# A change to a kernel

A Trainium2 kernel in raw Bass. Each change is traced through the code before it is run; then its result is given, and at the end why.

## The inputs

From the reference program:

~~~python
D_MODEL = 1024
BATCH = 1
SEQ = 512
DEPTH = 2
GRID_W = 64
N_MEM = 256
EPS = 1e-6
POOL_WIDTH = D_MODEL // 2
POOL_GROUPS = 4
POOL_GROUP_W = POOL_WIDTH // POOL_GROUPS
POOL_WINDOWS = (2, 4, 8, 16)
MLA_HEADS = 8
MLA_NOPE = 64
MLA_ROPE = 32
MLA_V = 64
MLA_QK = MLA_NOPE + MLA_ROPE
Q_LORA = D_MODEL // 4
KV_LORA = D_MODEL // 8
ROPE_THETA = 10000.0
Q_BLOCK = 128
W_IN_EVEN = POOL_WIDTH + Q_LORA + KV_LORA + MLA_ROPE
MIX_EVEN = POOL_WIDTH + MLA_HEADS * MLA_V
NA_HEADS = 16
NA_HEAD_DIM = 64
NA_KH = 8
NA_KW = 16
NA_WIDTH = NA_HEADS * NA_HEAD_DIM
MEM_HEADS = 4
MEM_HEAD_DIM = D_MODEL // MEM_HEADS
D_FF = 4 * D_MODEL
CTX_LEN = 256
N_RET_HEADS = 4
RET_HEAD_DIM = 128
N_GLA_HEADS = 4
GLA_KEY_DIM = 64
GLA_VAL_DIM = 128
GLA_GATE_RANK = 16
GLA_GATE_NORM = 16.0
D_FF_2 = 4 * D_MODEL
CHUNK = 64
ROPE_BASE = 10000.0
LN2 = 0.6931471805599453
RET_W = N_RET_HEADS * RET_HEAD_DIM
GLA_K = N_GLA_HEADS * GLA_KEY_DIM
GLA_V = N_GLA_HEADS * GLA_VAL_DIM
MIX_W = RET_W + GLA_V
def setup_inputs(seed=0):
    out = dict(first_inputs(seed))
    for name, value in second_inputs(seed + 1).items():
        if name != "x":
            out[name + "_2"] = value
    return out
def setup_inputs(seed=0):
    import zlib
    import numpy as np
    out = dict(_drawn_inputs(seed))
    spreads = {}
    factors = {'mix_norm_g': 4.163,
     'xattn_norm_g': 8.0,
     'mem_q_g': 8.0,
     'mem_tok_norm_g': 8.0,
     'mem_k_g': 8.0,
     'pool_scale': 4.696,
     'q_lora_g': 8.0,
     'kv_lora_g': 8.0,
     'mla_q_g': 8.0,
     'mla_k_g': 8.0,
     'na_q_g': 8.0,
     'na_k_g': 8.0,
     'na_rpb': 7.082,
     'ctx_2': 2.776,
     'norm1_g_2': 8.0,
     'gla_gate_b_2': 8.0,
     'gla_norm_g_2': 28.604,
     'norm2_g_2': 8.0,
     'final_g_2': 7.203}
    for name, (base, spread) in spreads.items():
        noise = np.random.default_rng([zlib.crc32(name.encode()), seed]).standard_normal(out[name].shape)
        drawn = base * np.exp(spread * noise) if base else spread * noise
        out[name] = jnp.asarray(drawn.astype(out[name].dtype))
    for name, factor in factors.items():
        out[name] = (out[name] * factor).astype(out[name].dtype)
    return out
~~~

## The kernel

This version passes the check below. Parts that the changes do not touch are left out, as marked.

~~~python
from contextlib import ExitStack
import concourse.bass as bass
import numpy as np
from concourse import mybir
F = mybir.dt.float32
R = mybir.dt.float32r
ALU = mybir.AluOpType
ACT = mybir.ActivationFunctionType
AX = mybir.AxisListType.X
EPS = 1e-6
S, C, D = 512, 256, 1024
NEG = -1.0e30
XR = 1408
XOFF = 640
VECS = [("mix_g0", 8), ("mix_g1", 8), ("xat_g0", 8), ("xat_g1", 8), ("ff_g0", 8), ("ff_g1", 8),
        ("mq_g0", 2), ("mq_g1", 2), ("mt_g", 8), ("mk_g", 2), ("pool_s", 4), ("ql_g", 2), ("kvl_g", 1),
        ("mlaq_g", 1), ("mlak_g", 1), ("naq_g", 1), ("nak_g", 1), ("n1_g0", 8), ("n1_g1", 8),
        ("n2_g0", 8), ("n2_g1", 8), ("gla_g0", 1), ("gla_g1", 1), ("fin_g", 8), ("decay", 16),
        ("ada_b0", 48), ("ada_b1", 48), ("cvec", 16)]
VOFF, VN = {}, 0
for _n, _w in VECS:
    VOFF[_n] = VN
    VN += _w
CSTS = [("ident", 128), ("ones", 128), ("blk64", 128), ("perm2d", 128), ("perm96", 128),
        ("LE", 128), ("GE", 128), ("GT", 128), ("LT", 128), ("namask", 64)]
COFF, CN = {}, 0
# ... lines 27 to 29 left out
class Engine:
    def __init__(self, sem):
        self.sem, self.n, self.queue, self.seen = sem, 0, [], {}
    def wait(self, *tokens):
        for t in tokens:
            if t is None:
                continue
            if isinstance(t, list):
                self.wait(*t)
                continue
            sem, value = t
            if self.seen.get(id(sem), 0) < value:
                self.seen[id(sem)] = value
                self.queue.append((None, sem, value))
    def __call__(self, fn, *tokens, inc=True):
        self.wait(*tokens)
        self.queue.append((fn, self.sem if inc else None, 1))
        if inc:
            self.n += 1
            return (self.sem, self.n)
        return None
    def last(self):
        return (self.sem, self.n)
    def emit(self, eng):
        for fn, sem, value in self.queue:
            if fn is None:
                eng.wait_ge(sem, value)
            else:
                ins = fn(eng)
                if sem is not None:
                    ins.then_inc(sem, value)
class Loader(Engine):
    def __init__(self):
        super().__init__(None)
        self.count = {}
    def load(self, sem, dst, src, *tokens):
        self.wait(*tokens)
        self.queue.append((lambda e, d=dst, s=src: e.dma_start(d, s), sem, 16))
        self.count[id(sem)] = self.count.get(id(sem), 0) + 16
        return (sem, self.count[id(sem)])
class Ring:
    def __init__(self, bufs):
        self.bufs, self.free, self.i = bufs, [[] for _ in bufs], -1
    def next(self):
        self.i = (self.i + 1) % len(self.bufs)
        return self.i, self.bufs[self.i], self.free[self.i]
def rows(ap):
    return ap.rearrange("(k p) n -> p k n", p=128)
MARKS = []
NPE = [0]
def program(nc, A, out):
    def mark(n):
        MARKS.append((n, sum(1 for q in pe.queue if q[0] is not None)))
    ctx = ExitStack()
    def sem(name):
        return ctx.enter_context(nc.semaphore(name))
    s_pe, s_act, s_dve = sem("s_pe"), sem("s_act"), sem("s_dve")
# ... lines 87 to 96 left out
    def place(shape, dt=F, offset=None):
        names[0] += 1
        n = int(np.prod(shape[1:])) * 4
        if offset is None:
            offset, at[0] = at[0], at[0] + (n + 31) // 32 * 32
        assert offset + n <= end, (shape, offset, n, end)
        return nc.alloc_sbuf_tensor_at(f"t{names[0]}", shape, dt, offset=offset)
    class Area:
        def __init__(self, base):
            self.at = base
        def __call__(self, shape, dt=F):
            t = place(shape, dt, self.at)
            self.at += (int(np.prod(shape[1:])) * 4 + 31) // 32 * 32
            return t
    X = place([128, 8, S])
    Y = place([128, 4096])
    CX = Y[:, 0:2048].rearrange("p (k t) -> p k t", k=8)
    memK = Y[:, 0:2048].rearrange("p (k t) -> p k t", k=8)
    memV = Y[:, 2048:4096].rearrange("p (i n) -> p i n", i=2)
    STG = [place([128, 2048]) for _ in range(2)]
    HL = [place([128, 2, 2048], R) for _ in range(2)]
    CST = place([128, CN])
    VEC = place([128, VN])
    MOD = [place([128, 48, 2]) for _ in range(2)]
    GM = place([128, 4, 8])
    SC = place([128, 16, 2])
    SIL = place([128, 8, 2])
    LG = place([128, 48])
    SQ = Ring([place([128, S]) for _ in range(2)])
    RS = Ring([place([128, S]) for _ in range(2)])
    TMP = Ring([place([128, S]) for _ in range(2)])
    ST4 = Ring([place([128, 4]) for _ in range(8)])
    DYN = at[0]
    HRoff = DYN
    HR = place([128, 2, 8, S + C], R, DYN)
# ... lines 132 to 134 left out
    P = [ctx.enter_context(nc.psum_tensor(f"ps{i}", [128, 512], F)) for i in range(8)]
    bf = [[] for _ in range(8)]
    def cst(name, rows_=128, cols=None):
        o = COFF[name]
        w = dict(CSTS)[name] if cols is None else cols
        return CST[0:rows_, o:o + w]
    def vec(name, i=0, n=1, rows_=128):
        o = VOFF[name] + i
        return VEC[0:rows_, o:o + n]
    cur = {"HR": HR}
    def barrier(*engines):
        every = [e.last() for e in (pe, act, dve) if e.n]
        for e in engines or (pe, act, dve, sp, pl):
            e.wait(*every)
    misc = {}
    groups = [0]
    def load(dst, src, *tokens, s=None, new=False):
        if new:
            groups[0] += 1
            misc["group"] = sem(f"s_load{groups[0]}")
        return sp.load(misc["group"] if s is None else s, dst, src, *tokens)
    plan = []
    def p_cols(name, w, c0s):
        for c0 in c0s:
            plan.append((rows(w)[:, :, c0:c0 + 256], 8, 256))
    def p_ff(w1, w2):
        def one(lst):
            for b in lst:
                plan.append(b)
        def f1(j):
            one([(rows(w1)[:, :, 512 * j + 256 * b:512 * j + 256 * b + 256], 8, 256) for b in range(2)])
        def f2(j):
            one([(rows(w2)[:, 4 * j:4 * j + 4, 512 * b:512 * b + 512], 4, 512) for b in range(2)])
# ... lines 168 to 190 left out
        def __init__(self):
            self.dmas, self.convs, self.takes = 0, 0, 0
            self.held = None
            self.landed, self.freed, self.ready = {}, {}, {}
            self.done = {}
# ... lines 196 to 223 left out
        def take(self):
            i = self.takes
            self.takes += 1
            c = i
            self.pump(c + 1)
            _, kc, n = plan[i]
            hl = HL[c % 2]
            self.cur = c
            return [hl[:, a, :].rearrange("p (k n) -> p k n", k=kc) for a in range(2)], self.ready[i]
        def give(self, token):
            self.done[self.cur] = token
    W = Stream()
    def mm(o, l, r, start, stop, *tokens, inc=False):
        return pe(lambda e: e.matmul(o, l, r, start=start, stop=stop, skip_group_check=True), *tokens, inc=inc)
    def tr(o, i, *tokens, inc=False, n=128):
        return pe(lambda e: e.transpose(o, i, cst("ident", n, n)), *tokens, inc=inc)
    def a_fn(o, i, f, *tokens, **kw):
        return act(lambda e: e.activation(o, i, f, **kw), *tokens)
    def exp_ln_tables():
        act.queue.append((lambda e: e.preload_act_table_set("natural_log_exp_and_others"), None, 0))
    def d_tt(o, a, b, op, *tokens):
        return dve(lambda e: e.tensor_tensor(o, a, b, op), *tokens)
    def d_ts(o, a, s1, s2, op0, op1, *tokens):
        return dve(lambda e: e.tensor_scalar(o, a, s1, s2, op0, op1), *tokens) if op1 is not None else \
            dve(lambda e: e.tensor_scalar(o, a, s1, None, op0), *tokens)
    def d_stt(o, a, s1, b, op0, op1, *tokens):
        return dve(lambda e: e.scalar_tensor_tensor(out=o, in0=a, scalar=s1, in1=b, op0=op0, op1=op1), *tokens)
    def d_cp(o, a, *tokens):
        return dve(lambda e: e.tensor_copy(o, a), *tokens)
    def split(hi, lo, src, *tokens):
        t = a_fn(hi, src, ACT.Copy, *tokens)
        u = d_tt(lo, src, hi.bitcast(F), ALU.subtract, t, *tokens)
        return [t, u]
    def rstds_begin(items, inv_n, rows_):
        res = []
        for ss, t in items:
            i, buf, free = RS.next()
            res.append([ss, i, buf[0:rows_, 0:ss.shape[-1]], t, free])
        for x in res:
            x[3] = d_ts(x[0], x[0], inv_n, EPS, ALU.mult, ALU.add, x[3])
        for x in res:
            x[3] = a_fn(x[2], x[0], ACT.Ln, x[3], x[4])
        for x in res:
            x[3] = a_fn(x[2], x[2], ACT.Exp, x[3], scale=-0.5)
        return res
    def rstds_end(res):
        for x in res:
            x[3] = d_stt(x[0], x[2], -0.5, x[0], ALU.mult, ALU.mult, x[3])
            x[3] = d_tt(x[0], x[0], x[2], ALU.mult, x[3])
            x[3] = d_stt(x[2], x[0], 1.5, x[2], ALU.add, ALU.mult, x[3])
        return [(i, o, t, t) for (_, i, o, t, _) in res]
    def rstds(items, inv_n, rows_):
        return rstds_end(rstds_begin(items, inv_n, rows_))
    def rstd(ss, n, inv_n, rows_, tss):
        return rstds([(ss, tss)], inv_n, rows_)[0]
    def sumsq(srcs, ones_, bank, off, n, rows_, tokens):
        o = P[bank][0:rows_, off:off + n]
        for j, s_ in enumerate(srcs):
            i, sq, free = SQ.next()
            t = a_fn(sq[0:rows_, 0:n], s_, ACT.Square, free, tokens)
            last = j == len(srcs) - 1
            t = mm(o, ones_, sq[0:rows_, 0:n], j == 0, last, t, bf[bank] if j == 0 else None, inc=True)
            SQ.free[i] = [t]
        return o, t
# ... lines 288 to 317 left out
                def rest(v=v, hi=hi, lo=lo, u=u, j=j, k=k, sh=None if shift is None else shift(k)):
                    if sh is None:
                        w = d_tt(lo, v, hi.bitcast(F), ALU.subtract, u)
                    else:
                        w = d_stt(lo, v, sh, hi.bitcast(F), ALU.add, ALU.subtract, u)
                    TMP.free[j] = [u, w]
                    th[k] += [u, w]
# ... lines 325 to 330 left out
    def gather(seg, src, n, tok):
        ring = (SQ, TMP)[seg]
        i, b, free = ring.next()
        t = a_fn(b[:, 0:n], src, ACT.Square, tok, free)
        ring.free[i] = [t]
        pending.append((seg, b[:, 0:n], n, ring, i, t))
    def flush_gathered():
        for (seg, v, n, ring, i, t) in pending:
            k, _ = gathered.get(seg, (0, None))
            t = mm(P[6 + seg][:, 0:n], cst("ones"), v, k == 0, k == 7, t, bf[6 + seg] if k == 0 else None, inc=True)
            ring.free[i] = [t]
            gathered[seg] = (k + 1, t)
        pending.clear()
    def taken(seg):
        flush_gathered()
        k, t = gathered.pop(seg)
        assert k == 8
        return 6 + seg, P[6 + seg][:, 0:(S, C)[seg]], t
    side = []
    def tick():
        while side:
            try:
                next(side[0])
                return
            except StopIteration:
                side.pop(0)
    def finish_side(g=None):
        while side and (g is None or g in side):
            tick()
    def later(g):
        side.append(g)
        return g
# ... lines 363 to 451 left out
    def cp(o, i, *tokens, scale=None, who=None):
        tog[0] ^= 1
        if tog[0] if who is None else who:
            if scale is not None:
                return a_fn(o, i, ACT.Copy, *tokens, scale=scale)
            return a_fn(o, i, ACT.Copy, *tokens)
        if scale is not None:
            return d_ts(o, i, scale, None, ALU.mult, None, *tokens)
        return d_cp(o, i, *tokens)
    class Modulation:
        def __init__(self, l, bufs, accs):
            self.l, self.bufs, self.at, self.landed, self.freed = l, bufs, 0, {}, {}
            self.accs = accs
            self.load(0)
            self.load(1)
        def load(self, b):
            if b < 24:
                dst = self.bufs[b % 2][:, :].rearrange("p (k n) -> p k n", k=8)
                self.landed[b] = pl.load(s_ada[b % 2], dst, rows(A["ada_w_2"][self.l])[:, :, 256 * b:256 * b + 256],
                                         self.freed.get(b - 2))
# ... lines 472 to 502 left out
    def feed_forward(segs, th, upd, ada=None):
        T = S + C if ada is None else S
        ar = Area(DYN + 2 * 8 * T * 4)
        HID = Ring([ar([128, 2, 4, T], R) for _ in range(2)])
# ... lines 507 to 509 left out
        def raws():
            if mod is not None:
                mod.step()
# ... lines 513 to 515 left out
            def evac(m, views, t):
                rd = []
                for (pv, t0, n) in views:
                    x, tb, fr = TMP.next()
                    v = tb[:, 0:n]
                    u = a_fn(v, pv, ACT.Relu, t, fr)
                    rd.append(u)
                    u = a_fn(v, v, ACT.Square, u)
                    w = split(hid[:, 0, m, t0:t0 + n], hid[:, 1, m, t0:t0 + n], v, u, free)
                    TMP.free[x] = w
                    done[m] += w
                return rd
# ... lines 528 to 531 left out
        def f2(j):
            i, hid, done = slots[j]
            for b in range(2):
                lin_block(hid, list(range(4)), segs, upd(j == 7), 512, done, m0=4 * b)
                HID.free[i] = [pe.last()]
                raws()
# ... lines 538 to 580 left out
                def divide(s_=s_, st=st, k=k, t=t, nrm=nrm):
                    t = dve(lambda e, a=st[:, 3:4], b=st[:, 2:3]: e.reciprocal(a, b), t)
                    t = d_ts(s_, s_, st[:, 3:4], None, ALU.mult, None, t)
                    ST4.free[k] = [t]
                    nrm.append(t)
# ... lines 586 to 640 left out
    def head_norm(srcs, n, ones_, inv_n, rows_, gains, dsts, tok, res, bank=6):
# ... lines 642 to 655 left out
    def rotate(x, n, perm, rows_, cos, sin, tok, bank=7):
        o = P[bank][0:rows_, 0:n]
        t = mm(o, perm, x, True, True, tok, bf[bank], inc=True)
        j, tb, fr = TMP.next()
        v = tb[0:rows_, 0:n]
        t1 = d_tt(v, o, sin, ALU.mult, t, fr, tok)
        bf[bank] = [t1]
        t2 = d_tt(x, x, cos, ALU.mult, t)
        t3 = d_tt(x, x, v, ALU.add, t1, t2)
        TMP.free[j] = [t3]
        return t3
    def add_x(segs_dst, scale=None):
        def update(last):
            def evac(m, views, t):
                rd = []
                for si, (pv, t0, n) in enumerate(views):
                    dst = segs_dst[si][:, m, :]
                    if scale is None:
                        u = d_tt(dst, pv, dst, ALU.add, t, xt[0])
                    else:
                        u = d_stt(dst, pv, scale(m, si), dst, ALU.mult, ALU.add, t, xt[0])
                    if last:
                        gather(si, dst, n, u)
                    rd.append(u)
                return rd
# ... lines 681 to 684 left out
    both = [(0, S), (S, C)]
    t_c = load(CST[:, :], A["cst"], new=True)
    ar = Area(D1)
    XIN = [ar([128, D]) for _ in range(4)]
    MIN = [ar([128, D]) for _ in range(2)]
    MT = ar([128, 8, C])
# ... lines 691 to 697 left out
    def transpose_in(tiles, dst):
        n = 128 * len(tiles)
        ts = []
        for k in range(8):
            bk = k % 4
            for i, tl in enumerate(tiles):
                t = tr(P[bk][:, 128 * i:128 * i + 128], tl[:, 128 * k:128 * k + 128],
                       bf[bk] if i == 0 else None, inc=i == len(tiles) - 1)
            u = cp(dst[:, k, :], P[bk][:, 0:n], t)
            bf[bk] = [u]
            ts.append(u)
        return ts
# ... lines 710 to 713 left out
    misc["sil"] = a_fn(SIL[:, :, :], vec("cvec", 0, 16).rearrange("p (k c) -> p k c", c=2), ACT.Silu)
    exp_ln_tables()
    dc = vec("decay", 0, 16)
    t = a_fn(LG[:, 0:16], dc, ACT.Exp)
    t1 = d_ts(LG[:, 16:32], LG[:, 0:16], -1.0, 1.0, ALU.mult, ALU.add, t)
    t2 = a_fn(LG[:, 32:48], LG[:, 16:32], ACT.Ln, t1)
    t = d_stt(LG[:, 0:16], LG[:, 16:32], -1.0, LG[:, 0:16], ALU.add, ALU.add, t1)
    t = dve(lambda e: e.reciprocal(LG[:, 16:32], LG[:, 16:32]), t, t2)
    t = d_tt(LG[:, 0:16], LG[:, 0:16], LG[:, 16:32], ALU.mult, t)
    t = d_tt(LG[:, 0:16], LG[:, 32:48], LG[:, 0:16], ALU.subtract, t, t2)
    for l in range(2):
        t = d_ts(LG[:, 8 * l + 4:8 * l + 8], LG[:, 8 * l + 4:8 * l + 8], -1.0, None, ALU.mult, None, t)
    misc["lg"] = t
    def transposes_of_x():
        pe.wait(t_x2)
        xt[0] = []
        for k in range(8):
            bk = 6 + k % 2
            for i in range(4):
                t = tr(P[bk][:, 128 * i:128 * i + 128], XIN[i][:, 128 * k:128 * k + 128],
                       bf[bk] if i == 0 else None, inc=i == 3)
            u = cp(X[:, k, :], P[bk][:, :], t)
            bf[bk] = [u]
            xt[0].append(u)
            if k % 2:
                yield
    later(transposes_of_x())
    ZB = place([128, 128], F, D1 + 60000)
    tz = dve(lambda e: e.memset(ZB[0:1, :], 0.0))
    n_rpb = 16 * 64 * 465
    t = load(A["bounce"][0:128].rearrange("(a n) -> a n", a=1), ZB[0:1, :], tz, s=s_bounce)
    t = load(A["bounce"][128 + n_rpb:256 + n_rpb].rearrange("(a n) -> a n", a=1), ZB[0:1, :], tz, s=s_bounce)
    for h in range(0, 16, 4):
        t = load(A["bounce"][128 + 29760 * h:128 + 29760 * (h + 4)].rearrange("(h c n) -> h c n", h=4, c=64),
                 bass.AP(A["na_rpb"].tensor, 465 * h, [[465, 4], [0, 64], [1, 465]]), s=s_bounce)
    misc["bounce"] = t
    mark('memkv')
    memt, memn = [], []
    def squares_of_x():
        for k in range(0, 8, 2):
            sq = []
            for kk in (k, k + 1):
                i, b, free = SQ.next()
                sq.append((i, b, a_fn(b[:, :], X[:, kk, :], ACT.Square, free, xt[0])))
            yield
            for j, (i, b, t) in enumerate(sq):
                t = mm(P[7][:, :], cst("ones"), b[:, :], k + j == 0, k + j == 7, t, bf[7] if k + j == 0 else None,
                       inc=True)
                SQ.free[i] = [t]
        misc["x"] = (7, P[7][:, :], t)
    gx = later(squares_of_x())
    def ev_k(m, views, t):
        u = d_cp(memK[:, m, :], views[0][0], t)
        memt.append(u)
        if m % 2:
            v = [memK[:, m - 1 + j, :] for j in range(2)]
            later(head_norm(v, C, cst("ones"), 1.0 / 256, 128, [vec("mk_g", 0), vec("mk_g", 1)], v, memt[m - 1:m + 1],
                            memn, bank=6))
        return [u]
    for b in range(4):
        lin_block(HR, list(range(8)), [(S, C)], ev_k, 256, th, m0=2 * b)
    def ev_v(i, pv, t, cb):
        u = cp(memV[:, i - 4, 256 * cb:256 * cb + 256], pv, t, who=cb % 2)
        memt.append(u)
        return u
    for b in range(4):
        lin_tok([4, 5], ev_v, th, b)
    finish_side(gx)
    def pool_and_mla():
        barrier(act, dve, sp)
        HR = cur["HR"]
        th = norm_to_hr([(X, S, 0, lambda k: vec("mix_g0", k), None, misc["x"])], xt[0])
        ar = Area(D1S)
        M = ar([128, 2, 8, S], R)
        CQ = ar([128, 2, S])
        CKV = ar([128, S])
        KR = ar([128, S])
        U = ar([128, S + 32])
        U2 = ar([128, S + 32])
        INV = ar([128, 4, S])
        PW = ar([128, 4, 128])
        WQ = ar([128, 2, 768])
        WKV = ar([128, 1024])
        PB = ar([128, 2, S])
        tw = load(INV[:, :, :], A["poolinv"], new=True)
        tw = load(PW[:, :, :], A["pool_w"][0].rearrange("g c d -> c g d"))
        tw = load(WQ[:, :, :], rows(A["w_uq"][0]))
        tw = load(WKV[:, :], A["w_ukv"][0])
        z = dve(lambda e: e.memset(U[:, :], 0.0))
        z = dve(lambda e: e.memset(U2[:, :], 0.0))
        busy = [z]
        got, mt, gens = {}, {}, {}
        tq, tkv = [], []
        def mix(m, tb, t1):
            yield
            o = P[6 + m % 2][:, :]
            t2 = mm(o, PW[:, m, :], tb, True, True, t1, tw, bf[6 + m % 2], inc=True)
            t3 = a_fn(M[:, 0, m, :], o, ACT.Copy, t2, scale=vec("pool_s", m))
            t3 = d_stt(M[:, 1, m, :], o, vec("pool_s", m), M[:, 0, m, :].bitcast(F), ALU.mult, ALU.subtract, t3)
            bf[6 + m % 2] = [t3]
            mt[m] = [t3]
        def ev(m, views, t):
            pv = views[0][0]
            if m < 4:
                cp_ = d_cp(U[:, 16:16 + S], pv, t, busy[0])
                a, b = U, U2
                lo, hi = 8, 8 + S + 15
                t1 = d_tt(b[:, lo:hi], a[:, lo - 1:hi - 1], a[:, lo:hi], ALU.add, cp_)
                a, b = b, a
                step = 1
                for _ in range(m):
                    lo, hi = lo + step, hi - step
                    if step == 4:
                        lo, hi = 16, 16 + S
                    t1 = d_tt(b[:, lo:hi], a[:, lo - step:hi - step], a[:, lo + step:hi + step], ALU.add, t1)
                    a, b = b, a
                    step *= 2
                t1 = d_tt(b[:, 16:16 + S], a[:, 16:16 + S], INV[:, m, :], ALU.mult, t1, tw)
                if m > 1:
                    finish_side(gens[m - 2])
                tb = PB[:, m % 2, :]
                t1 = d_tt(tb, b[:, 16:16 + S], pv, ALU.subtract, t1, mt.get(m - 2))
                z1 = dve(lambda e: e.memset(U[:, :], 0.0), t1)
                busy[0] = dve(lambda e: e.memset(U2[:, :], 0.0), z1)
                gens[m] = mix(m, tb, t1)
                if m < 2:
                    later(gens[m])
                return [t1]
            if m < 6:
                got[m] = d_cp(CQ[:, m - 4, :], pv, t)
                if m == 5:
                    v = [CQ[:, 0, :], CQ[:, 1, :]]
                    later(head_norm(v, S, cst("ones"), 1.0 / 256, 128, [vec("ql_g", 0), vec("ql_g", 1)], v,
                                    [got[4], got[5]], tq, bank=6))
            elif m == 6:
                got[m] = d_cp(CKV[:, :], pv, t)
                later(head_norm([CKV[:, :]], S, cst("ones"), 1.0 / 128, 128, [vec("kvl_g", 0)], [CKV[:, :]],
                                [got[6]], tkv, bank=7))
            else:
                got[m] = a_fn(KR[64:96, :], pv[96:128, :], ACT.Copy, t)
            return [got[m]]
        lin_block(HR, list(range(8)), lat, ev, 256, th, tiles=[(96, 6), (128, 7)])
        for b in (2, 0, 1):
            lin_block(HR, list(range(8)), lat, ev, 256, th, m0=2 * b)
        barrier(act, dve, sp)
        a2, a3 = Area(HRoff), Area(D1S + 2 * 16384 + 8192)
        CS = a2([96, S])
        SN = a2([96, S])
        SB = Ring([a2([128, 4, S]) for _ in range(2)])
        V = a3([128, 4, 512])
        QK = Ring([a2([96, 2, S]), a3([96, 2, S])])
        PT = Ring([a2([128, 4, S]), ar([128, 4, S])])
        WKVh = WKV[:, :].rearrange("p (h n) -> p h n", n=128)
        tr_ = load(CS[:, :], A["cos96"], new=True)
        tr_ = load(SN[:, :], A["sin96"])
        tv = []
        qk, preps = {}, {}
        def prep(h):
            i, b, free = QK.next()
            x = [b[:, 0, :], b[:, 1, :]]
            ones_ = cst("ones", 96, 96)
            for kk in range(2):
                t = mm(P[6][0:96, :], WQ[:, kk, 96 * h:96 * h + 96], CQ[:, kk, :], kk == 0, kk == 1,
                       bf[6] if kk == 0 else None, tq, inc=kk == 1)
            u0 = a_fn(x[0], P[6][0:96, :], ACT.Copy, t, free)
            bf[6] = [u0]
            t = mm(P[7][0:64, :], WKVh[:, h, 0:64], CKV[:, :], True, True, bf[7], tkv, inc=True)
            u1 = a_fn(x[1][64:96, :], KR[64:96, :], ACT.Copy, free)
            u1 = a_fn(x[1][0:64, :], P[7][0:64, :], ACT.Copy, t, free)
            bf[7] = [u1]
            yield
            sq = []
            for a, u in ((0, u0), (1, u1)):
                j, sb_, fr = SQ.next()
                sq.append((j, sb_[0:96, :], a_fn(sb_[0:96, :], x[a], ACT.Square, fr, u)))
            yield
            sums = []
            for a in range(2):
                j, v, t = sq[a]
                t = mm(P[6 + a][0:96, :], ones_, v, True, True, t, bf[6 + a], inc=True)
                SQ.free[j] = [t]
                sums.append((P[6 + a][0:96, :], t))
            res = []
            begun = rstds_begin(sums, 1.0 / 96, 96)
            bf[6] = bf[7] = [pe.last()]
            yield
            for a, (j, r, t1, t3) in enumerate(rstds_end(begun)):
                bf[6 + a] = [t1]
                res.append([d_stt(x[a], x[a], vec(("mlaq_g", "mlak_g")[a], 0, 1, 96), r, ALU.mult, ALU.mult, t3)])
                RS.free[j] = res[a]
            yield
            done = [rotate(x[a], S, cst("perm96", 96, 96), 96, CS[:, :], SN[:, :], res[a] + [tr_], bank=6 + a)
                    for a in range(2)]
            qk[h] = (i, x[0], x[1], done)
        def value(i):
            t = mm(P[i][:, :].rearrange("p (h n) -> p h n", n=64), CKV[:, 128 * i:128 * i + 128], WKVh[:, :, 64:128],
                   True, True, bf[i], tkv, inc=True)
            u = cp(V[:, i, :], P[i][:, :], t)
            bf[i] = [u]
            tv.append(u)
        finish_side()
        g0, g1, g2, g3 = prep(0), prep(1), gens[2], gens[3]
        for g in (g2, g3):
            next(g)
        next(g0)
        next(g0)
        next(g1)
        value(0)
        value(1)
        next(g0)
        value(2)
        value(3)
        next(g0)
        next(g1)
        next(g0, None)
        next(g1)
        next(g1)
        next(g2, None)
        next(g3, None)
        next(g1, None)
        preps[0] = preps[1] = None
        def scores(h, qt):
            i, q, k, t = qk[h]
            return [(q[:, 128 * qt:128 * qt + 128], k[:, :])]
        def release(h, t):
            QK.free[qk[h][0]] = [t]
            if h + 2 < 8:
                preps[h + 2] = later(prep(h + 2))
        def ready(h):
            if preps[h] is not None:
                finish_side(preps[h])
            return tv + qk[h][3]
        t2 = softmax_attention(8, 512, SB, PT, scores, 96 ** -0.5, None,
                               lambda h, kt, m: V[:, kt, 64 * h:64 * h + 64], 1, ready,
                               lambda h, m: (64 * (h % 2), 64 * (h % 2) + 64, M, 4 + h // 2), release,
                               (0, 1))
        return M, [mt[k] if k < 4 else t2[k] for k in range(8)]
    class AreaPair:
        def __init__(self, a, top, b):
            self.a, self.top, self.b = a, top, b
        def __call__(self, shape, dt=F):
            n = int(np.prod(shape[1:])) * 4
            return self.a(shape, dt) if self.a.at + n <= self.top else self.b(shape, dt)
    def neighbourhood():
        barrier()
        HR = cur["HR"]
        th = norm_to_hr([(X, S, 0, lambda k: vec("mix_g1", k), None, taken(0))], xt[0])
        ar = Area(D1S)
        M = place([128, 2, 8, S], R, ar.at)
        Q = ar([128, 8, S])
        K = ar([128, 8, S])
        V = ar([128, 4, D])
        gens, nt = {}, [[] for _ in range(8)]
        def ev(m, views, t):
            dst = (Q if m < 8 else K)[:, m % 8, :]
            u = cp(dst, views[0][0], t)
            gens[m] = later(head_norm([dst], S, cst("blk64"), 1.0 / 64, 128, [vec("naq_g" if m < 8 else "nak_g")],
                                      [dst], [u], nt[m % 8], bank=6 + m % 2))
            return [u]
        for b in range(8):
            lin_block(HR, list(range(8)), lat, ev, 256, th, m0=2 * b)
        def evv(i, pv, t, cb):
            return cp(V[:, i, 256 * cb:256 * cb + 256], pv, t, who=i // 2 % 2)
        for b in range(4):
            lin_tok(list(range(4)), evv, th, b)
        finish_side()
        barrier(act, dve, sp)
        a2 = AreaPair(Area(HRoff), HRoff + 32768, ar)
        SB = Ring([a2([128, 4, S]) for _ in range(2)])
        PT = Ring([a2([128, 4, S]) for _ in range(2)])
        BT = Ring([a2([128, 16, 64]) for _ in range(2)])
        t_b = [misc["bounce"]]
        bt = {}
        def bias_load(h):
            i, b, free = BT.next()
            g = A["bounce"]
            for half in range(2):
                base = 128 + 64 * 465 * h + 15 - 31 * half
                src = bass.AP(g.tensor, base, [[464, 64], [31, 16], [1, 64]])
                t = load(b[64 * half:64 * half + 64, :, :], src, free, t_b, s=s_bias[i])
            bt[h] = (i, b, t)
        def bias_mask(h):
            i, b, t = bt[h]
            m = cst("namask").rearrange("p (a k) -> p a k", a=1).broadcast_to([128, 16, 64])
            bt[h] = (i, b, d_tt(b[:, :, :], b[:, :, :], m, ALU.add, t))
        bias_load(0)
        bias_mask(0)
        def bias(h, qt):
            i, b, u = bt[h]
            if qt == 0 and h < 15:
                bias_load(h + 1)
            if qt == 3 and h < 15:
                bias_mask(h + 1)
            BT.free[i] = [(s_dve, dve.n + 1)]
            return b[:, 7 - 2 * qt:15 - 2 * qt, :], u
        def hp(h):
            return 64 * (h % 2), 64 * (h % 2) + 64
        def scores(h, qt):
            a, b = hp(h)
            return [(Q[a:b, h // 2, 128 * qt:128 * qt + 128], K[a:b, h // 2, :])]
        t2 = softmax_attention(16, 512, SB, PT, scores, 0.125, bias,
                               lambda h, kt, m: V[:, kt, 64 * h:64 * h + 64], 1, lambda h: nt[h // 2],
                               lambda h, m: (*hp(h), M, h // 2))
        return M, t2
    def mem_attention(l):
        barrier()
        HR = cur["HR"]
        th = norm_to_hr([(X, S, 0, lambda k: vec(f"xat_g{l}", k), None, taken(0))], xt[0])
        ar = Area(D1S)
        Q = ar([128, 8, S])
        SB = Ring([ar([128, 4, 256]) for _ in range(2)])
        PT = Ring([ar([128, 2, S]) for _ in range(2)])
        tqs = []
        def ev(m, views, t):
            u = cp(Q[:, m, :], views[0][0], t)
            tqs.append(u)
            if m % 2:
                h = m // 2
                v = [Q[:, 2 * h + j, :] for j in range(2)]
                gens[h] = later(head_norm(v, S, cst("ones"), 1.0 / 256, 128,
                                          [vec(f"mq_g{l}", 0), vec(f"mq_g{l}", 1)], v, tqs[2 * h:2 * h + 2],
                                          tn[h], bank=6 + h % 2))
            return [u]
        tn, gens = [[] for _ in range(4)], {}
        for b in range(4):
            lin_block(HR, list(range(8)), lat, ev, 256, th, m0=2 * b)
        def ready(h):
            finish_side(gens[h])
            return [tn[h], memt, memn]
        t2 = softmax_attention(4, 256, SB, PT,
                               lambda h, qt: [(Q[:, 2 * h + j, 128 * qt:128 * qt + 128], memK[:, 2 * h + j, :])
                                              for j in range(2)],
                               1.0 / 16, None, lambda h, kt, m: memV[:, kt, 256 * h + 128 * m:256 * h + 128 * m + 128],
                               2, ready, lambda h, m: (0, 128, HR, 2 * h + m))
        return HR, t2
    def project_out(xr, segs, th, upd):
        for b in range(4):
            lin_block(xr, list(range(8)), segs, upd(True), 256, th, m0=2 * b)
        xt[0] = [dve.last()]
    def out_split(dst, k, r0, r1, src, tok):
        t = a_fn(dst[r0:r1, 0, k, 0:S], src, ACT.Copy, tok)
        return [t, d_tt(dst[r0:r1, 1, k, 0:S], src, dst[r0:r1, 0, k, 0:S].bitcast(F), ALU.subtract, t)]
    for e in (dve, pe, act):
        e.wait(t)
    cur["HR"] = place([128, 2, 8, S], R, DYN)
    for l in range(2):
        mark(f'mix{l}')
        xr, th = pool_and_mla() if l == 0 else neighbourhood()
        mark('out')
        project_out(xr, lat, th, add_x([X]))
        mark('mem')
        xr, th = mem_attention(l)
        mark('memout')
        project_out(xr, lat, th, add_x([X]))
        mark('ff')
        barrier()
        th = norm_to_hr([(X, S, 0, lambda k: vec(f"ff_g{l}", k), None, taken(0))], xt[0])
        feed_forward(lat, th, add_x([X]), ada=l)
        xt[0] = [dve.last()]
    mark('ctxin')
    barrier()
    cur["HR"] = HR
    ar = Area(D1)
    CIN = [ar([128, D]) for _ in range(2)]
    for i in range(2):
        t_x = load(CIN[i][:, :], A["ctx_2"][0, 128 * i:128 * i + 128, :], new=i == 0)
    pe.wait(t_x)
    transpose_in(CIN, CX)
    barrier()
    def modulation(l, which, norm):
        o = 24 * which
        for c in range(2):
            t = d_stt(GM[:, c, :], MOD[l][:, o + 8:o + 16, c], 1.0, vec(norm, 0, 8), ALU.add, ALU.mult)
        return t
    def norm_mod(l, which, norm, ctx_too):
        t = modulation(l, which, norm)
        o = 24 * which
        streams = [(X, S, 0, lambda k: GM[:, 0, k:k + 1], lambda k: MOD[l][:, o + k, 0:1], taken(0))]
        if ctx_too:
            streams.append((CX, C, S, lambda k: GM[:, 1, k:k + 1], lambda k: MOD[l][:, o + k, 1:2],
                            taken(1) if 1 in gathered or any(p[0] == 1 for p in pending) else None))
        return norm_to_hr(streams, [t, xt[0]])
    def hybrid(l, need_ctx):
        T = S + C
        mark('B2proj_ret')
        barrier()
        th = norm_mod(l, 0, f"n1_g{l}", True)
        ar = Area(D1)
        MR = ar([128, 4, T])
        Q = ar([128, 4, T])
        K = ar([128, 4, T])
        V = ar([128, 6, 512])
        CT = ar([128, XR])
        DR = ar([128, XR])
        segs_q = both if need_ctx else lat
        t_r = load(CT[:, 0:S], A["cos2d"], new=True)
        t_r = load(CT[:, S:2 * S], A["sin2d"])
        t_d = load(DR[:, :], A["drel"], new=True)
        def turned(x, t, bank):
            yield
            rotate(x, S, cst("perm2d"), 128, CT[:, 0:S], CT[:, S:2 * S], [t, t_r], bank=bank)
        def ev_qk(m, views, t):
            rd = []
            for (pv, t0, n) in views:
                if m < 4:
                    u = a_fn(Q[:, m, t0:t0 + n], pv, ACT.Copy, t, scale=128 ** -0.5)
                    x = Q[:, m, 0:S]
                else:
                    u = d_cp(K[:, m - 4, t0:t0 + n], pv, t)
                    x = K[:, m - 4, 0:S]
                if t0 == 0:
                    later(turned(x, u, 6 + m % 2))
                rd.append(u)
            return rd
        def ev_gate(dst, off):
            def ev(m, views, t):
                return [a_fn(dst[:, m - off, t0:t0 + n], pv, ACT.Silu, t) for (pv, t0, n) in views]
            return ev
        def ev_v(dst, scale=None):
            def ev(i, pv, t, cb):
                return cp(dst[:, i, 256 * cb:256 * cb + 256], pv, t, who=i // 2 % 2)
            return ev
# ... lines 1136 to 1177 left out
        def weights(h):
            lf, lb = LG[:, 8 * l + h:8 * l + h + 1], LG[:, 8 * l + 4 + h:8 * l + 5 + h]
            tct[h] = []
            for c0, c1 in ((640, 1152), (256, 640), (1152, 1408), (0, 256)):
                v, r = CT[:, c0:c1], DR[:, c0:c1]
                t = d_ts(v, r, lb, None, ALU.mult, None, dve.last())
                t = d_stt(v, r, lf, v, ALU.mult, ALU.min, t)
                tct[h].append((c0, c1, a_fn(v, v, ACT.Exp, t)))
        def part(h, c0, n):
            return [t for (a, b, t) in tct[h] if a < c0 + n and c0 < b]
# ... lines 1188 to 1204 left out
        def key_values(h, i, q0, n, first, last, j, a, t):
            ob = 2 + 2 * (h % 2) + (q0 > 0)
            t = mm(P[ob][:, 0:n], V[:, i, 128 * h:128 * h + 128], a[:, 0:n], first, last, t,
                   bf[ob] if first else None, inc=True)
            SQ.free[j] = [t]
            return t
# ... lines 1211 to 1232 left out
        MG = ar([128, 4, T])
        GQ = ar([128, 2, T])
        GK = ar([128, 2, T])
        KT = ar([128, 6, 256])
        GV = ar([128, 6, 512])
        DT = ar([33, T])
        UP = ar([33, 512])
        rest = ar.at
        t_up = load(UP[:, :], A[f"up{l}"], new=True)
        def ev_gqk(m, views, t):
            rd = []
            for (pv, t0, n) in views:
                if m < 2:
                    rd.append(a_fn(GQ[:, m, t0:t0 + n], pv, ACT.Copy, t, scale=0.125))
                else:
                    rd.append(d_cp(GK[:, m - 2, t0:t0 + n], pv, t))
            return rd
        def ev_d(m, views, t):
            return [a_fn(DT[0:32, t0:t0 + n], pv[96:128, :], ACT.Copy, t) for (pv, t0, n) in views]
        lin_block(HR, list(range(8)), segs_q, ev_gqk, 256, th, m0=0)
        lin_block(HR, list(range(8)), both, ev_gqk, 256, th, m0=2, keep=True)
# ... lines 1254 to 1259 left out
        lin_block(HR, list(range(8)), both, ev_d, 256, th, tiles=[(128, 0)])
# ... lines 1261 to 1266 left out
        G = a2([128, 6, 256])
        QD = a2([128, 2, T])
        KI = a2([128, 2, T])
        KE = a2([128, 6, 256])
        STT = a2([128, 2, 12, 128])
        O = a2([128, 4, T])
        DEC = a2([128, 2, 12])
# ... lines 1274 to 1363 left out
            def inside(i, par):
                b0, bk = 64 * par, par
                for x in range(2):
                    t = mm(P[bk][:, 128 * x:128 * x + 128], KI[b0:b0 + 64, x, 128 * i:128 * i + 128],
                           QD[b0:b0 + 64, x, 128 * i:128 * i + 128], True, True, bf[bk] if x == 0 else None,
                           tki[x], tqd[x], inc=True)
                j, a, fr = SQ.next()
                t = d_ts(a[:, 0:256], P[bk][:, 0:256], 3.0e38, -3.0e38, ALU.min, ALU.max, t, fr)
                bf[bk] = [t]
                mk = cst(msk).rearrange("p (a k) -> p a k", a=1).broadcast_to([128, 2, 128])
                av = a[:, 0:256].rearrange("p (a k) -> p a k", a=2)
                return j, a, dve(lambda e, av=av, mk=mk: e.tensor_tensor(av, av, mk, ALU.mult), t)
# ... lines 1376 to 1443 left out
                def rest(h=h, t0=t0, n=n, v=v, u=u):
                    th[4 + h] += [u, d_tt(HR[:, 1, 4 + h, t0:t0 + n], v, HR[:, 0, 4 + h, t0:t0 + n].bitcast(F),
                                          ALU.subtract, u)]
# ... lines 1447 to 1461 left out
    XN = ar([128, 8, S])
    OT = [ar([128, D]) for _ in range(4)]
# ... lines 1464 to 1481 left out
        def _(e):
            sp.emit(e)
        @block.tensor
        def _(e):
            pe.emit(e)
        @block.scalar
        def _(e):
            act.emit(e)
        @block.vector
        def _(e):
            dve.emit(e)
        @block.gpsimd
        def _(e):
            pl.emit(e)
# ... lines 1496 to 1545 left out
NAMES = ["x", "mem", "w_mem_q", "w_mem_o", "w_ff1", "w_ff2", "w_mem_kv", "w_in_e", "pool_w", "w_uq", "w_ukv",
# ... lines 1547 to 1549 left out
    def pk(v):
        return v.reshape(-1, 128).T
    def pad(v):
        o = np.zeros((128, 1), v.dtype)
        o[:len(v), 0] = v
        return o
# ... lines 1556 to 1579 left out
def build(nc, arrays):
    A = {n: nc.dram_tensor(f"in_{n}", x.shape, F, kind="ExternalInput").ap() for n, x in arrays.items()}
    A["bounce"] = nc.dram_tensor("bounce", (16 * 64 * 465 + 256,), F).ap()
    out = nc.dram_tensor("out_0", (1, S, D), F, kind="ExternalOutput").ap()
    program(nc, A, out)
def kernel(**inputs):
    import concourse.bacc as bacc
    from concourse.bass_utils import run_bass_kernel_spmd
    arrays = lay_out(inputs)
    nc = bacc.Bacc("TRN2", target_bir_lowering=False, num_devices=1)
    build(nc, arrays)
    r = run_bass_kernel_spmd(nc, [{f"in_{n}": x for n, x in arrays.items()}], core_ids=[0])
    return r.results[0]["out_0"]
~~~

## The check

Each version is built for the chip and then run in the instruction-level simulator with its race detector on. The run must end, and the outputs must be finite and agree with the reference within bounds. A version can fail by a data race, a semaphore race, a deadlock, NaN or inf, wrong values, a read of memory that it has not written, or a refusal by the build. The simulator fills memory that was never written with NaN and refuses most reads of bytes that still belong to an earlier tile.

## Change 1, to the kernel above

~~~diff
--- before.py
+++ after.py
@@ -911,6 +911,8 @@
             u = cp(V[:, i, :], P[i][:, :], t)
             bf[i] = [u]
             tv.append(u)
+        for i in range(4):
+            value(i)
         finish_side()
         g0, g1, g2, g3 = prep(0), prep(1), gens[2], gens[3]
         for g in (g2, g3):
@@ -918,18 +920,14 @@
         next(g0)
         next(g0)
         next(g1)
-        value(0)
-        value(1)
+        next(g2, None)
+        next(g3, None)
         next(g0)
-        value(2)
-        value(3)
         next(g0)
         next(g1)
         next(g0, None)
         next(g1)
         next(g1)
-        next(g2, None)
-        next(g3, None)
         next(g1, None)
         preps[0] = preps[1] = None
         def scores(h, qt):
~~~

### Trace

1. The hunks. Hunk 1 adds `for i in range(4): value(i)` before `finish_side()`; it touches banks P[0..3], `bf[0..3]`, V, CKV, WKVh, `tkv` and `tv`. Hunk 2 drops the four separate `value` calls and moves `next(g2, None)` and `next(g3, None)` from after `g1`'s fourth segment to before `g0`'s third. That touches P[6], P[7], `bf[6]`, `bf[7]`, M tiles 2 and 3, PB and `mt`.

2. Is `tkv` filled when `value(0)` is queued? `mm(..., tkv, ...)` reads the list at the call, so an empty list would give no wait. CKV's `head_norm` enters `side` at m == 6, in the first `lin_block`. The later blocks run b = 2, 0, 1, giving m = 4,5, then 0,1, then 2,3. At m = 2, `finish_side(gens[0])` ticks `side[0]` until `gens[0]` is gone. `side` is first in, first out and `gens[0]` was appended after both head norms, so both are exhausted by then. The body of `head_norm` is partly left out; its last argument is the result list, and exhaustion is all that the old `finish_side()` gave as well. At m = 3, `finish_side(gens[1])` runs too, so `side` holds none of this function's generators before hunk 1.

3. Has WKV landed for PE? `value` names no `tw`. `gens[0]` has already queued `mm(o, PW..., t1, tw, ...)` on PE, and `tw` is the fourth load on one semaphore, value 64, which covers INV, PW, WQ and WKV in full. DMA completion is counted to the full total, so the later PE matmuls read landed bytes.

4. May V be written this early? In bytes from D1S: M 32768, CQ to 36864, CKV to 38912, KR to 40960. V starts at 2*16384+8192 = 40960 and ends at 49152, over U (to 43136), U2 (to 45312) and the start of INV. Their last accesses are the m = 3 DVE ops and memsets. `barrier(act, dve, sp)` precedes the calls, and `cp` writes V only on ACT or DVE, both of which wait for the last DVE token. `g2` and `g3` read PB and PW, beyond INV's end at 53504. CKV and KR stay below V.

5. Banks of `value`: for i = 0, 1, 2, 3 the matmul waits `bf[i]`, the copy waits the matmul, and `bf[i] = [u]` follows. Each bank is used once, and `tv` still receives four tokens. The inner code of `lin_block` that set `bf[0..3]` is left out; the same lists are taken as before, with no bank user removed between.

6. Next, P[6] and P[7] in the new order: g0 s1, g0 s2, g1 s1, g2, g3, g0 s3, g0 s4, g1 s2, g0 s5, g1 s3, g1 s4, g1 s5. After g1 s1, `bf[6] = [u0]` and `bf[7] = [u1]`, the ACT copies that read those banks. g2's matmul into P[6] waits `bf[6]`, ACT reads it, DVE reads it after ACT, and `bf[6] = [t3]`. g3 does the same on P[7]. g0 s3 then waits `bf[6 + a]`, the DVE tokens.

7. The dangerous window is s3 to s4: `bf[6] = bf[7] = [pe.last()]` records only PE while DVE and ACT still use the sums in PSUM. Does anything enter it? g0's s3 and s4 are now adjacent, and g1's s3 and s4 are adjacent. g0 s5 rotates under `bf[6 + a] = [t1]` set in s4. g1 s3 comes after `rotate` leaves `bf[bank] = [t1]`. The mix generators fall outside both windows.

8. Rings: g0 s2 holds SQ slots 0 and 1 until s3 frees them. `mix` takes no SQ, TMP or RS slot, so an intervening g2 cannot alias them. g1 s2 still comes after g0 s3.

9. Could the reordering deadlock? Every token used by the moved calls names an instruction already queued, including `tb`'s `t1` and `tw`. The written order is itself a valid schedule, so no cycle arises. `next(g2)` first reaches its `yield`, and the second `next` with default None completes it. `mt[2]` and `mt[3]` exist before `return M, [...]`.

10. Operands and arithmetic are unchanged: the same matmuls, fp32 copies and destinations, merely issued in another order. The riskiest new access is g2/g3 overwriting P[6] and P[7] just after g1 s1; `bf[6 + m % 2]` in `mix` closes it, and the early CKV read is closed by `finish_side(gens[m - 2])`. A pass is the forecast.

Verdict before the run: it passes the check (chance of passing: 95 in 100).

### Result

The version passed the check.

## Why change 1 passed

A near version failed with a data race:

~~~text
PsumBankConflict: PSUM bank conflict (core 0): PE WRITE(ps6) and the earlier DVE WRITE(ps6) both use PSUM bank 6, partitions 0-31, and nothing orders them: the earlier instruction is DVE instruction #169 and engine PE is only synchronized with DVE instructions through #166.
Prior Instruction I-23434 : DVE TensorScalarPtr wait:S[s_pe]>=78 out=[dt.float32@ps6_set:[[512, 96], [1, 512]]] in=[dt.float32@ps6_set:[[512, 96], [1, 512]], 0.010416666666666666, 0.000001] op0=AluOpType.mult reverse0=False op1=AluOpType.add reverse1=False apply_transpose=False is_tensor_scalar_addr=False is_scalar_tensor_tensor=False is_tensor_tensor_scan=False negate_second_output=False  update:S[s_dve]++1
[cut]
~~~

From that version to this one:

~~~diff
--- before.py
+++ after.py
@@ -921,7 +921,7 @@
         next(g0)
         next(g1)
-        next(g0)
         next(g2, None)
         next(g3, None)
+        next(g0)
         next(g0)
         next(g1)
~~~

The fragile place is the gap between `prep`'s third and fourth segments. There `rstds_begin` queues an in-place DVE `d_ts` on the sums in P[6] and P[7], then ACT's Ln reads them. Yet `bf[6] = bf[7] = [pe.last()]` records only PE. The fourth segment's `rstds_end` loop sets `bf[6 + a] = [t1]`, a DVE token.

The near version ran `g2` and `g3` inside g0's gap, so `mix`'s matmul waited on `bf[6 + m % 2]` and got a PE token. The message fits: the earlier instruction is a DVE mult by 0.010416666666666666 (1/96) and add of 1e-6 on 96 partitions of ps6, #169, while PE is synchronized only through #166. The later PE write is likely `g2`'s matmul, since its instruction is cut.

Here `next(g2, None)` and `next(g3, None)` stand before g0's third segment. `bf[6]` and `bf[7]` then hold g1's ACT copy tokens, and `mix` leaves `[t3]`, a DVE token after both readers, for the next PE write.

The deciding rule is in the code: unless PE is ordered after them in another way, a bank's `bf` entry must cover the earlier ACT and DVE accesses to a quadrant of that bank when the next matmul into it is queued. The Trainium skill's PSUM page adds that two engines on one bank and quadrant at once collide in hardware.

The trace in hindsight. The forecast was right. Steps 6 and 7 decided it: step 7 names the `bf[6] = bf[7] = [pe.last()]` window, and the near version's message shows that it is real. Recounted: four loads give 64; V spans 40960 to 49152 from D1S; U ends at 43136, U2 at 45312, INV at 53504; the segment order in step 6 matches the code. Step 2 rested partly on `head_norm` and step 5 on `lin_block`, both left out. The pass settles both for the simulator, along with the early V write over U, U2 and part of INV.

To carry over. When generator steps that share PSUM banks are reordered, list what each bank's release entry holds at every yield, and admit no other bank user where the entry names only PE while DVE or ACT still uses the bank.
